# A change to a kernel

A Trainium2 kernel in raw Bass. Each change is traced through the code before it is run; then its result is given, and at the end why.

## The inputs

From the reference program:

~~~python
D_MODEL = 1024
BATCH = 1
SEQ = 128
DEPTH = 2
DEC_BATCH = 1
DEC_SEQ = 256
PAST_LEN = 128
GRID_W = 64
N_EVEN = (DEPTH + 1) // 2
N_ODD = DEPTH // 2
H_A = 4
DK_A = D_MODEL // 16
DV_A = D_MODEL // 8
GK_RANK = 16
GATE_TEMP = 16.0
H_B = 4
DK_B = D_MODEL // 16
DV_B = D_MODEL // 8
CHUNK = 64
REC_SIZES = (H_A * DK_A, H_A * DK_A, H_A * DV_A, H_A * DV_A, H_B * DK_B, H_B * DK_B, H_B * DV_B, H_B * DV_B, 2 * GK_RANK, 4 * H_B)
REC_IN = sum(REC_SIZES)
REC_OUT = H_A * DV_A + H_B * DV_B
HY_ORDER = 2
HY_EMB = 33
HY_BANDS = (HY_EMB - 1) // 2
HY_FFN = 64
HY_TARGET = 1e-2
HY_FAST_PCT = 0.3
HY_SLOW_PCT = 1.5
HY_MAX_DECAY = abs(math.log(HY_TARGET)) / HY_FAST_PCT
HY_MIN_DECAY = abs(math.log(HY_TARGET)) / HY_SLOW_PCT
N_GROUPS = 4
EXP_PER_GROUP = 4
N_EXPERTS = N_GROUPS * EXP_PER_GROUP
TOP_K = 2
D_EXPERT = D_MODEL // 2
N_MOD = 6
POS_THETA = 10000.0
EPS = 1e-6
kernel_name = 'hybrid_prefix_diffusion_gla_mlstm_hyena_hmoe'
~~~

The reference program's inputs, by name, type and shape:

~~~text
x_prompt: float32 [1, 128, 1024]
x_sample: float32 [1, 256, 1024]
state_gla: float32 [1, 1, 2, 4, 64, 128]
state_mlstm_c: float32 [1, 1, 2, 4, 64, 128]
state_mlstm_n: float32 [1, 1, 2, 4, 64]
state_mlstm_m: float32 [1, 1, 2, 4]
c: float32 [1, 1024]
c_ctx: float32 [1024]
norm1_w: float32 [2, 1024]
norm2_w: float32 [2, 1024]
norm_f_w: float32 [1024]
ada_w: float32 [2, 1024, 6144]
ada_b: float32 [2, 6144]
rec_w_in: float32 [1, 1024, 3120]
gla_gk_w: float32 [1, 2, 16, 256]
gla_gk_b: float32 [1, 2, 256]
mlstm_gate_b: float32 [1, 2, 2, 4]
gla_norm_w: float32 [1, 128]
mlstm_norm_w: float32 [1, 128]
rec_w_out: float32 [1, 1024, 1024]
hy_w_in: float32 [1, 1024, 3072]
hy_conv_w: float32 [1, 3, 3072]
hy_f_w1: float32 [1, 33, 64]
hy_f_b1: float32 [1, 64]
hy_f_freq1: float32 [1, 64]
hy_f_w2: float32 [1, 64, 64]
hy_f_b2: float32 [1, 64]
hy_f_freq2: float32 [1, 64]
hy_f_w3: float32 [1, 64, 4096]
hy_f_bias: float32 [1, 2, 1024]
hy_w_out: float32 [1, 1024, 1024]
moe_w_group: float32 [2, 1024, 4]
moe_b_group: float32 [2, 4]
moe_w_router: float32 [2, 1024, 16]
moe_b_router: float32 [2, 16]
moe_w_gate: float32 [2, 16, 1024, 512]
moe_w_up: float32 [2, 16, 1024, 512]
moe_w_down: float32 [2, 16, 512, 1024]
~~~

## The kernel

This version passes the check below. Parts that the changes do not touch are left out, as marked.

~~~python
import math
from contextlib import ExitStack
import numpy as np
import concourse.bass as bass
from concourse import mybir
F32 = mybir.dt.float32
U32 = mybir.dt.uint32
I32 = mybir.dt.int32
ALU = mybir.AluOpType
ACT = mybir.ActivationFunctionType
AX = mybir.AxisListType
P = 128
D = 1024
DC = D // P
LP, LS = 128, 256
T = LP + LS
NT = T // P
SEQS = [(0, LP), (LP, T)]
H = 4
DK, DV = 64, 128
RANK = 16
NMOD = 6
NG, EPG = 4, 4
NE = NG * EPG
CAP, CAP2 = 96, 64
NTILE = CAP // 32
FIXED = 3
RANKS = NE - FIXED
HALF = RANKS // 2
RANK_AT = [None] * FIXED + [0, 6, 1, 7, 2, 8, 3, 9, 4, 10, 5, 11, 12]
CAPS = [CAP if r is None or r < HALF else CAP2 for r in RANK_AT]
BASES = [p * CAP if r is None else FIXED * CAP + r * CAP - max(r - HALF, 0) * (CAP - CAP2) for p, r in enumerate(RANK_AT)]
ROWS = sum(CAPS)
TILES = [c // 32 for c in CAPS]
# ... lines 35 to 38 left out
DE = D // 2
EPS = 1e-6
RING = 6
SLOT = 4096
# ... lines 43 to 46 left out
def tables():
# ... lines 48 to 56 left out
    def half(t, L):
# ... lines 58 to 67 left out
        return np.linspace(np.float32(a), np.float32(b), n, dtype=np.float32)
# ... lines 69 to 86 left out
def build(nc, A, O):
    ctx = ExitStack()
    with ctx:
# ... lines 90 to 92 left out
        def S(name):
            if name not in semaphores:
                semaphores[name] = ctx.enter_context(nc.semaphore(name))
            return semaphores[name]
        ring = sb("ring", [P, RING, SLOT])
        xT = sb("xT", [P, DC, T])
        uT = sb("uT", [P, DC, T])
        tc_ = sb("tab_common", [P, 3 * P + NT + 4 + NE])
        ident, strict, iota = tc_[:, 0:P], tc_[:, P:2 * P], tc_[:, 2 * P:3 * P]
# ... lines 102 to 116 left out
        WORK = 19716
        work = sb("work", [P, WORK])
# ... lines 119 to 126 left out
            def get(self, n, high=False, parts=P):
                if high:
                    a, self.high = self.high, self.high + n
                    assert self.high <= 2 * SLOT, self.high
                    return ring[0:parts, 4:6, :].rearrange("p a b -> p (a b)")[:, a:a + n]
                a, self.at = self.at, self.at + n
                assert self.at <= WORK, self.at
                return work[0:parts, a:a + n]
# ... lines 135 to 137 left out
        def claim(key, bank=None, keep=()):
            if bank is None:
                while turn[0] % 8 in keep:
                    turn[0] += 1
                bank = turn[0] % 8
                turn[0] += 1
            bank_uses[bank] += 1
            jobs[key] = (bank, bank_uses[bank])
            return bank
        bank_full = [S(f"bank{b}_full") for b in range(8)]
        bank_free = [S(f"bank{b}_free") for b in range(8)]
        def bank(key):
            return ps[jobs[key][0]]
        def opened(eng, key):
            b, use = jobs[key]
            if use > 1:
                eng.wait_ge(bank_free[b], use - 1)
        def full(eng, key):
            b, use = jobs[key]
            eng.wait_ge(bank_full[b], use)
        def done(ins, key):
            ins.then_inc(bank_full[jobs[key][0]], 1)
        def free(ins, key):
            ins.then_inc(bank_free[jobs[key][0]], 1)
# ... lines 162 to 220 left out
        for m in range(DC):
            claim(("ro", m), m % 6)
            if m == 2:
                claim("f1", 5)
# ... lines 225 to 230 stand in the diff
            claim(("rtt", l), 1)
            for j in range(NT):
# ... lines 233 to 235 left out
            for p in range(NE):
                for h in range(2):
# ... lines 238 to 243 stand in the diff
                    claim((l, p, "HT", i), 2 + par)
                    claim((l, p, "Y", i), 4 + par)
# ... lines 246 to 251 left out
                    claim(("K", 0, q), n)
            for j in range(NT):
# ... lines 254 to 261 stand in the diff
                for n in range(2 * NT):
                    claim(("filt", 1) + divmod(n, 2), (1, 2, 3, 6, 4, 5)[n])
# ... lines 264 to 290 left out
        slot_uses = [0] * RING
# ... lines 292 to 294 left out
        def add_load(key, slot, src, last, wait=None):
            slot_uses[slot] += 1
            loads[key] = (slot, slot_uses[slot], 0)
            order.append(("load", slot, src, last, wait))
# ... lines 299 to 310 left out
        for n, slot in enumerate((4, 5, 0, 1)):
# ... lines 312 to 320 left out
        for j, slot in zip((0, 1, 2, 3, 8, 9, 10, 11), (2, 3, 0, 1) * 2):
            add_ada(1, j, slot)
        for j in range(2):
            add_load(("ro", j), 2 + j, cols(A["rec_w_out"][0], j), ("ro", 4 * j + 3))
# ... lines 325 to 331 stand in the diff
        HIN_SLOT = (3, 4, 1, 2, 3, 4)
        add_load("w3", 0, A["hy_f_w3"][0], ("filt", 3, NT - 1, 1))
# ... lines 334 to 339 left out
        moe_base[1] = list(slot_uses)
        add_moe(1)
        def loaded(eng, key):
            slot, use, _ = loads[key]
            eng.wait_ge(S(f"slot{slot}_loaded"), 16 * use)
            return ring[:, slot, :]
        def moe_src(l, kind, e):
            if kind < 2:
                w = (A["moe_w_gate"], A["moe_w_up"])[kind]
                return w[l, e].rearrange("(p k) n -> p k n", p=P)
            return A["moe_w_down"][l, e].rearrange("(k p) n -> p k n", p=P)
# ... lines 351 to 357 left out
        a.at = 0
        B_ = a.get(4 * T).rearrange("p (m t) -> p m t", m=4)
# ... lines 360 to 402 left out
        a.at = 0
        stage = a.get(2 * NT * D)
        utok = a.get(NT * D).rearrange("p (j d) -> p j d", j=NT)
        ug = a.get(2 * D).rearrange("p (u d) -> p u d", u=2)
        a.at = 18436
        lg = a.get(NT * 20).rearrange("p (j c) -> p j c", j=NT)
        R4 = [a.get(NT * 4).rearrange("p (j c) -> p j c", j=NT) for _ in range(12)]
        R1 = [a.get(NT) for _ in range(10)]
        R5 = [a.get(NT * 5).rearrange("p (j c) -> p j c", j=NT) for _ in range(2)]
        R16 = [a.get(NT * 16).rearrange("p (j c) -> p j c", j=NT) for _ in range(4)]
# ... lines 413 to 418 stand in the diff
        diag = a.get(2 * D).rearrange("p (v m n) -> p v m n", v=2, m=DC)
        a.at = 9216
        shift_bc = a.get(2 * D).rearrange("p (v d) -> p v d", v=2)
        a.at = 3072
        wrm = a.get(2 * DC * 32).rearrange("p (v k c) -> p v k c", v=2, k=DC)
        rkey, small, base, step_ = (a.get(NE) for _ in range(4))
# ... lines 425 to 432 stand in the diff
        sg = b.get(2 * P).rearrange("p (u n) -> p u n", u=2)
        hh = b.get(2 * P).rearrange("p (u n) -> p u n", u=2)
        hT = b.get(2 * P).rearrange("p (u n) -> p u n", u=2)
        ysb = b.get(2 * NTILE * 256).rearrange("p (u i n) -> p u i n", u=2, i=NTILE)
        assert b.at <= 2 * NT * D
        b = Arena()
        xov = b.get(D).rearrange("p (k s) -> p k s", k=DC)
# ... lines 440 to 454 stand in the diff
        x1_tok = a.get(NT * D).rearrange("p (j d) -> p j d", j=NT)
# ... lines 456 to 465 left out
        assert a.at == 18436
# ... lines 467 to 469 left out
        Kf = [ring[:, slot, 0:6 * 512].rearrange("p (q n) -> p q n", q=6) for slot in (5, 1)]
        Fo = ring[:, 1, 3072:4096].rearrange("p (r n) -> p r n", r=2)
        Fs = ring[:, 3, 0:2048].rearrange("p (g r n) -> p g r n", g=2, r=2)
        Pr = ring[:, 3, 2048:4096].rearrange("p (g r n) -> p g r n", g=2, r=2)
# ... lines 474 to 480 left out
        def bc(ap, shape):
            return ap.to_broadcast(shape)
# ... lines 483 to 489 left out
        def u_ready(eng, name, m):
            eng.wait_ge(S("u_chunks"), UMODS.index(name) * DC + m + 1)
        def add_shift(eng, name, m):
            l, part = MODV[name]
            eng.wait_ge(S("xn"), UMODS.index(name) * DC + m + 1)
            for q, (a0, a1) in enumerate(SEQS):
                out, src, b_ = uT[:, m, a0:a1], squares[name][:, m, a0:a1], mod(l, part, m, q)
                ins = eng.activation(out, src, ACT.Identity, bias=b_)
            ins.then_inc(S("u_chunks"), 1)
        def evacuated(eng, key):
            b, use = jobs[key]
            eng.wait_ge(bank_free[b], use)
# ... lines 502 to 508 left out
        def _(sp):
            slot_last = [None] * RING
            def load(item):
                _, slot, src, last, _ = item
# ... lines 513 to 523 left out
                sp.dma_start(dst, src).then_inc(S(f"slot{slot}_loaded"), 16)
                slot_last[slot] = last
            def moe_loads(l):
                def load_part(kind, e, u):
                    k = 8 if kind < 2 else 4
                    sp.dma_start(ring[:, 3 * u + kind, :].rearrange("p (k n) -> p k n", k=k),
                                 moe_src(l, kind, e)).then_inc(S(f"slot{3 * u + kind}_loaded"), 16)
                def store(p):
                    u, n = p % 2, TILES[p]
                    for i in range(n):
                        evacuated(sp, (l, p, "Y", i))
                    dst = y_dram[BASES[p]:BASES[p] + CAPS[p], :].rearrange("(i t) (q n) -> q t i n", t=32, q=4)
                    for q in range(4):
                        sp.dma_start(dst[q], ysb[32 * q:32 * q + 32, u, 0:n, :]).then_inc(S(f"y{u}_stored"), 16)
                def expert_at(p):
                    if RANK_AT[p] is None:
                        return p
                    return sp.value_load(turns[0:1, RANK_AT[p]:RANK_AT[p] + 1], min_val=FIXED, max_val=NE - 1)
# ... lines 542 to 562 stand in the diff
                            full(sp, ("num", NT - 1, 1, 1))
                            full(sp, "shw")
                            sp.wait_ge(S("states_stored"), 16 * 14)
                        elif slot < 4 and slot_last[slot][0] == "ada_halves":
                            sp.wait_ge(S("ada_halves"), slot_last[slot][1])
                        elif slot < 4:
# ... lines 569 to 583 stand in the diff
                for slot in (0, 1, 3, 4):
                    slot_last[slot] = l
                for item in ahead[l]:
                    load(item)
# ... lines 588 to 594 stand in the diff
            def overflow_sp(l):
# ... lines 596 to 601 stand in the diff
                        with sp.Fori(0, NE) as e:
                            n = e + NE * c
                            sp.wait_ge(S(f"over{l}_y_stored"), 16 * n + 16)
                            sp.dma_start(ug[:, 0, :], x_dram[ROWS:, :].rearrange("(e s) d -> e s d", s=P)[e + c * NE]).then_inc(S(f"over{l}_rows"), 16)
                            for kind in range(3):
                                k = 8 if kind < 2 else 4
                                sp.dma_start(ring[:, 1 + kind, :].rearrange("p (k n) -> p k n", k=k),
                                             moe_src(l, kind, e)).then_inc(S(f"over{l}_loaded"), 16)
                            sp.wait_ge(S(f"over{l}_y"), n + 1)
                            sp.dma_start(y_dram[ROWS:, :].rearrange("(e s) d -> e s d", s=P)[e + c * NE],
                                         yov).then_inc(S(f"over{l}_y_stored"), 16)
# ... lines 613 to 624 left out
            for j in range(NT):
                sp.wait_ge(S("out_rows"), j + 1)
                dst = O[0][0] if j == 0 else O[1][0, (j - 1) * P:j * P, :]
                sp.dma_start(dst, x_out[:, j, :]).then_inc(S("y_out_stored"), 16)
            sp.wait_ge(S("y_out_stored"), 16 * NT)
        @block.gpsimd
        def _(pool):
# ... lines 632 to 642 left out
            base = w_in.shape[2] - 16
            pool.dma_start(wg[:, :, 0:32], w_in[:, :, base - 32:base]).then_inc(S("wg_loaded"), 16)
            for q in range(4):
                typ, d = q // 2, q % 2
                pool.dma_start(wg[:, :, 32 + 32 * q:36 + 32 * q],
                               w_in[:, :, base + 8 * d + 4 * typ:base + 8 * d + 4 * typ + 4]).then_inc(S("wg_loaded"), 16)
# ... lines 649 to 675 left out
            for a0, p_, n in ((0, P, ROWS // P), (ROWS // P * P, ROWS % P, 1)):
                pool.dma_start(x_dram[a0:a0 + p_ * n, :].rearrange("(p a) (h n) -> p (a h) n", p=p_, n=512),
                               bc(zeros[0:p_].unsqueeze(1), [p_, 2 * n, 512])).then_inc(S("x_rows_cleared"), 16)
# ... lines 679 to 690 left out
            for l in range(2):
                for q in range(2):
                    pool.tensor_tensor(shw_in[:, :, 2 * l + q, :], wr[:, :, l, :],
                                       bc(ada[:, l, 3 * DC:4 * DC, q:q + 1], [P, DC, NG + NE]), ALU.mult).then_inc(S("shift_terms"), 1)
# ... lines 695 to 698 left out
            for d in range(2):
# ... lines 700 to 703 left out
                at = (LP - 1, 0)[d]
                pool.wait_ge(S("m_rows"), 1)
                pool.dma_start(O[5][0, 0, d].rearrange("(h o) -> h o", o=1), g36[32 * d:32 * d + 4, 2, at:at + 1]).then_inc(S("states_stored"), 16)
# ... lines 707 to 714 left out
            ):
                pool.dma_start(dst, src).then_inc(S("hy_small_loaded"), 16)
# ... lines 717 to 733 left out
            def moe(l):
# ... lines 735 to 737 left out
                for n, j in enumerate(BY_ROWS):
                    pool.wait_ge(S("u_rows"), NT * l + n + 1)
                    for q in range(2):
                        pool.indirect_dma_start(x_dram, bass.IndirectOffsetOnAxis(ap=ridx[:, j, q:q + 1], axis=0),
                                                utok[:, j, :], None).then_inc(S("x_rows_stored"), 16)
                pool.wait_ge(S("x_rows_stored"), 16 * 2 * NT * (l + 1))
                for p in range(1, NE):
                    u, n = p % 2, CAPS[p]
                    if p >= 2:
# ... lines 747 to 758 stand in the diff
                    for n in range(2 * NE * OVF):
                        pool.dma_start(x_dram[ROWS + 64 * n:ROWS + 64 * n + 64, :].rearrange("p (h n) -> p h n", h=2),
                                       bc(zeros[0:64].unsqueeze(1), [64, 2, 512])).then_inc(S(f"over{l}_cleared"), 16)
                    pool.wait_ge(S(f"over{l}_cleared"), 16 * 2 * NE * OVF)
                    for j in range(NT):
                        for q in range(2):
                            pool.indirect_dma_start(x_dram, bass.IndirectOffsetOnAxis(ap=ridx[:, j, q:q + 1], axis=0),
                                                    utok[:, j, :], None).then_inc(S(f"over{l}_scattered"), 16)
# ... lines 767 to 770 left out
                with pool.Else():
                    token_rows(y_dram[0:ROWS, :])
# ... lines 773 to 775 left out
            for st in range(4):
                pool.wait_ge(S("cross"), st + 1)
                pool.tensor_tensor(Pr[:, :, 0, :], Pr[:, :, 0, :], Pi[:, :, 1, :], ALU.subtract).then_inc(S("y_re"), 1)
                pool.wait_ge(S("y_re"), st + 1)
                pool.wait_ge(S("y_im"), st + 1)
                pool.tensor_tensor(Fs[:, 1, :, :], Pr[:, 0, :, :], Pr[:, 1, :, :], ALU.subtract).then_inc(S("z_odd"), 1)
                for q in (4, 5):
                    evacuated(pool, ("F", st, q))
                pool.tensor_tensor(Yp[:, 0, :], Yp[:, 0, :], Yq[:, 1, :], ALU.subtract).then_inc(S("y_prompt"), 1)
# ... lines 785 to 793 left out
            for v in range(2):
                pool.tensor_tensor(gate_bc[:, v, :], gate_bc[:, v, :], nf_bc, ALU.add).then_inc(S("mod_rows_ready"), 1)
# ... lines 796 to 799 left out
        def _(act):
            nchain = [0]
            def chain(ins):
                nchain[0] += 1
                ins.then_inc(S("act_chain"), 1)
                act.wait_ge(S("act_chain"), nchain[0])
# ... lines 806 to 815 left out
            ):
                act.dma_start(dst, src).then_inc(S("vec_rows_loaded"), 16)
# ... lines 818 to 899 left out
            act.copy(atok, bank("mtok")[:, 0:108].rearrange("p (j c) -> p j c", j=NT)).then_inc(S("atok"), 1)
# ... lines 901 to 949 left out
            def first_rows(j):
                act.wait_ge(S(f"token_rows_{j}"), 32)
                act.activation(cmb[:, 0, j, :], cmb[:, 0, j, :], ACT.Copy, scale=R1[4][:, j:j + 1]).then_inc(S("y_first"), 1)
            def moe(l):
# ... lines 954 to 982 left out
                def rows_out(p, i):
                    full(act, (l, p, "Y", i))
                    if i == 0 and p // 2 + l:
                        act.wait_ge(S(f"y{p % 2}_stored"), 64 * (p // 2 + l * (NE // 2)))
# ... lines 987 to 989 left out
                free(act.copy(xg[:, 0, 4:8, 0:CAPS[0]],
                              bank((l, 0, "X", 1))[:, 0:4 * CAP].rearrange("p (k s) -> p k s", k=4)[:, :, 0:CAPS[0]]), (l, 0, "X", 1))
                for i in range(TILES[0]):
                    silu(0, i)
                for i in range(TILES[0] - 1):
                    rows_out(0, i)
                rows_in(1)
                for p in range(1, NE):
                    for i in range(TILES[p]):
# ... lines 999 to 1001 left out
                        else:
                            rows_out(p - 1, TILES[p - 1] - 1)
                        if i == 0 and p < NE - 1:
                            rows_in(p + 1)
                        if i == 1 and l == 1 and p in KEEP_AT:
# ... lines 1007 to 1012 stand in the diff
                with act.If(over > CAP):
                    with act.Fori(0, NE * OVF) as n:
                        act.wait_ge(S(f"over{l}_x"), n + 1)
                        act.copy(xov[:, 0:4, :], ps[0][:].rearrange("p (k s) -> p k s", k=4)).then_inc(S(f"over{l}_xcopy"), 1)
# ... lines 1017 to 1019 left out
                        act.copy(yov[:, 0:512], ps[5][:]).then_inc(S(f"over{l}_ya"), 1)
# ... lines 1021 to 1069 left out
            for j in range(NT):
                act.wait_ge(S("final_rows"), j + 2)
# ... lines 1072 to 1075 left out
        def _(v):
            nchain = [0]
            def chain(ins):
                nchain[0] += 1
                ins.then_inc(S("dve_chain"), 1)
                v.wait_ge(S("dve_chain"), nchain[0])
# ... lines 1082 to 1091 left out
            def ada_cols(l, pair):
                key = ("adac", l, pair)
                at = V_ADA + l * NMOD * DC + 2 * DC * pair
# ... lines 1095 to 1099 left out
            def gains(name):
                l, part = MODV[name]
                evacuated(v, ("adac", l, (part + 1) // 2))
                if name != "rec":
                    v.wait_ge(S("xn"), UMODS.index(name) * DC)
# ... lines 1105 to 1108 left out
                v.wait_ge(S("mA_ready"), UMODS.index(name) + 1)
# ... lines 1110 to 1164 left out
            for m in range(4):
                for a0, a1 in SEQS:
                    src, dst = B_[:, m, a0:a1], gt[:, m, a0:a1]
                    if m >= 2:
                        src, dst = src[:, ::-1], dst[:, ::-1]
# ... lines 1170 to 1180 left out
            v.tensor_tensor(gt.rearrange("p m (j t) -> p (m j) t", j=NT), gt.rearrange("p m (j t) -> p (m j) t", j=NT),
                            bc(refs.rearrange("p m j -> p (m j)").unsqueeze(2), [P, 4 * NT, P]),
                            ALU.subtract).then_inc(S("gla_diff"), 1)
# ... lines 1184 to 1206 left out
            v.tensor_tensor(g36[:, 6, :], g36[:, 5, :], g36[:, 3, :], ALU.subtract).then_inc(S("m_rows"), 1)
# ... lines 1208 to 1273 left out
            for j in range(NT):
                for d in range(2):
                    for hp in range(2):
# ... lines 1277 to 1282 left out
                        for hh_ in range(2):
                            dst = hs[:, j, (2 * hp + hh_) * DV:(2 * hp + hh_ + 1) * DV]
                            src = bank(key)[:, hh_ * 129:hh_ * 129 + DV]
# ... lines 1286 to 1339 left out
            for l in range(2):
                for j in range(NT):
                    at = (2 * l + min(j, 1)) * 20
# ... lines 1343 to 1371 left out
            def first_of(out, vals, tmp, top):
                chain(v.tensor_reduce(top, vals, AX.X, ALU.max))
                chain(v.tensor_tensor(tmp, vals, bc(top.unsqueeze(2), [P, NT, 4]), ALU.is_equal))
                chain(v.tensor_tensor(tmp, tmp, bc(w4.unsqueeze(1), [P, NT, 4]), ALU.mult))
                chain(v.tensor_reduce(R1[9], tmp, AX.X, ALU.max))
                chain(v.tensor_tensor(out, tmp, bc(R1[9].unsqueeze(2), [P, NT, 4]), ALU.is_equal))
            def final_rows():
                ms, rms_, r = R1[6], R1[8], R1[7]
                def scaled(j):
                    v.wait_ge(S("head_rms"), NT + j + 1)
                    chain(v.reciprocal(r[:, j:j + 1], rms_[:, j:j + 1]))
                    v.scalar_tensor_tensor(x_out[:, j, :], x_tok[:, j, :], r[:, j:j + 1], nf_bc, ALU.mult, ALU.mult).then_inc(S("out_rows"), 1)
                v.wait_ge(S("mod_rows_ready"), 6)
                v.wait_ge(S("mod_rows_loaded"), 112)
# ... lines 1386 to 1395 stand in the diff
                    if j:
                        scaled(j - 1)
                scaled(NT - 1)
            def moe(l):
# ... lines 1400 to 1405 left out
                v.reciprocal(R1[6], R1[8]).then_inc(S("token_rstd"), 1)
                v.wait_ge(S("token_rstd"), l + 1)
                logits = bank(("rtt", l))[:, 0:96].rearrange("p (j c) -> p j c", j=NT)[:, :, 0:NG + NE]
                free(v.tensor_tensor(lg, logits, bc(R1[6].unsqueeze(2), [P, NT, NG + NE]), ALU.mult), ("rtt", l))
# ... lines 1410 to 1412 left out
                gmax, m1, m2, esum, w1, w2 = R1[:6]
# ... lines 1414 to 1430 left out
                v.tensor_tensor(R5[0][:, :, 4:5], m2.unsqueeze(2), m1.unsqueeze(2), ALU.subtract).then_inc(S("exp_in"), 1)
# ... lines 1432 to 1436 left out
                def add_shift_rows(j):
# ... lines 1438 to 1440 left out
                    v.tensor_tensor(utok[:, j, :], utok[:, j, :], shift_bc[:, min(j, 1), :], ALU.add).then_inc(S("u_rows"), 1)
# ... lines 1442 to 1470 left out
                for q, oh in ((0, o1), (1, o2)):
                    chain(v.tensor_tensor(t16, rows, oh, ALU.mult))
                    chain(v.tensor_reduce(R1[7 + q], t16, AX.X, ALU.add))
                    ins = v.tensor_copy(ridx[:, :, q:q + 1], R1[7 + q].unsqueeze(2))
# ... lines 1475 to 1480 left out
                chain(v.tensor_scalar(w1.unsqueeze(2), e5, 1.0, None, ALU.add))
                chain(v.tensor_tensor(w1, w1, esum, ALU.mult))
                chain(v.reciprocal(w1, w1))
                chain(v.tensor_tensor(w2.unsqueeze(2), w1.unsqueeze(2), e5, ALU.mult))
                rank0, expert = bc(rank[0:1].unsqueeze(1), [1, RANKS, RANKS]), bc(iota[0:1, FIXED:NE].unsqueeze(1), [1, RANKS, RANKS])
                chain(v.tensor_tensor(above[0:1], rank0, bc(iota[0:1, 0:RANKS].unsqueeze(2), [1, RANKS, RANKS]), ALU.is_equal))
# ... lines 1487 to 1489 left out
                chain(v.tensor_tensor(cnt, cnt, small, ALU.add))
# ... lines 1491 to 1496 stand in the diff
                    ins.then_inc(S("final_rows"), 1)
# ... lines 1498 to 1529 left out
                with v.If(over > CAP):
                    full(v, (l, NE - 1, "Y", TILES[NE - 1] - 1))
                    with v.Fori(0, NE * OVF) as n:
# ... lines 1533 to 1539 left out
                        v.tensor_copy(yov[:, 512:], ps[6][:]).then_inc(S(f"over{l}_y"), 1)
# ... lines 1541 to 1550 left out
                def combined(j):
                    v.wait_ge(S(f"token_rows_{j}"), 32)
# ... lines 1553 to 1574 left out
            for m in range(3 * DC):
                dst = zc[:, m % 2, :] if m < 2 * DC else x2T[:, m - 2 * DC, :]
                src = bank(("z", m))
# ... lines 1578 to 1596 left out
            for st, (c, od) in enumerate(STAGES):
                half = slice(c * 512, (c + 1) * 512)
# ... lines 1599 to 1604 left out
                v.tensor_tensor(Pi, Kgh, bc(Fs[:, :, 1:2, :], [P, 2, 2, 512]), ALU.mult).then_inc(S("cross"), 1)
# ... lines 1606 to 1634 left out
        def _(pe):
            def transposes(key, blocks):
                opened(pe, key)
                for at, src in blocks:
                    p, n = src.shape
                    ins = pe.transpose(bank(key)[0:n, at:at + p], src, ident[0:p, 0:p])
                done(ins, key)
            def accumulate(key, out, pairs):
                n = len(pairs)
                for i, (lhsT, rhs) in enumerate(pairs):
                    ins = pe.matmul(out, lhsT, rhs, start=(i == 0), stop=(i == n - 1))
                return ins
# ... lines 1647 to 1907 left out
            def first_taps(st):
                c, od = STAGES[st]
                key, at = ("hb", st), (2 * od + 1) * D + c * 512
                opened(pe, key)
                done(pe.matmul(bank(key)[64:65, :], h2T[0:64, 0:1], w3[0:64, at:at + 512], start=True, stop=True), key)
            def filters(st):
# ... lines 1914 to 1916 left out
                for j in range(NT):
                    for kind in range(2):
                        key = ("filt", st, j, kind)
                        opened(pe, key)
                        at = (2 * od + 1 - kind) * D + c * 512
# ... lines 1922 to 1934 left out
            def moe(l):
# ... lines 1936 to 1958 left out
                base = moe_base[l]
                def rows_t(p, h):
                    u, n_ = p % 2, CAPS[p]
                    key = (l, p, "X", h)
                    if h == 0:
                        pe.wait_ge(S(f"rows{u}_loaded"), 16 * (l * (NE // 2 - 1 + u) + p // 2 + u))
# ... lines 1965 to 1969 left out
                def gate_up(p, i, half):
                    u = p % 2
                    key = (l, p, "GU", i)
                    if half == 0:
                        if i == 0:
                            for h in range(2):
                                evacuated(pe, (l, p, "X", h))
                            for n in range(3 * u, 3 * u + 2):
                                pe.wait_ge(S(f"slot{n}_loaded"), 16 * (base[n] + 1 + p // 2))
                        opened(pe, key)
                    for k in range(4 * half, 4 * half + 4):
                        for q in range(4):
                            at = k * DE + q * P
                            ins = pe.matmul(bank(key)[32 * q:32 * q + 32, 0:2 * P].rearrange("p (a n) -> p a n", a=2),
                                            xg[:, u, k, 32 * i:32 * i + 32], ring[:, 3 * u:3 * u + 2, at:at + P],
                                            start=(k == 0), stop=(k == DC - 1))
                    if half == 1:
                        done(ins, key)
                def hidden_t(p, i):
                    key = (l, p, "HT", i)
                    opened(pe, key)
                    evacuated(pe, (l, p, "GU", i))
# ... lines 1992 to 2007 stand in the diff
                pe.wait_ge(S("first_slots"), l + 1)
                for h in range(2):
                    opened(pe, (l, 0, "X", h))
                for n, j in enumerate(BY_ROWS):
                    pe.wait_ge(S("u_rows"), NT * l + n + 1)
                    for h in range(2):
                        key = (l, 0, "X", h)
                        for q in range(4):
                            k = 4 * h + q
                            ins = pe.matmul(bank(key)[:, q * CAP:(q + 1) * CAP], utok[:, j, k * P:(k + 1) * P], oh0[:, j, :],
                                            start=(n == 0 and q == 0), stop=(n == NT - 1 and q == 3))
                        if n == NT - 1:
                            done(ins, key)
# ... lines 2021 to 2032 left out
                for p in range(1, NE):
                    for i in range(TILES[p]):
                        late = (p, i - 1) if i else (p - 1, TILES[p - 1] - 1)
# ... lines 2036 to 2041 left out
                        if i == 1 and l == 1 and p in KEEP_AT:
# ... lines 2043 to 2048 stand in the diff
                    first_taps(0)
                hidden_t(NE - 1, TILES[NE - 1] - 1)
                down(NE - 1, TILES[NE - 1] - 1)
                pe.wait_ge(S("overflow_flag"), l + 1)
                over = pe.value_load(flag[0:1, 0:1], min_val=0, max_val=T + CAP - CAP2)
                with pe.If(over > CAP):
                    for i in range(TILES[NE - 1]):
                        evacuated(pe, (l, NE - 1, "Y", i))
                    with pe.Fori(0, NE * OVF) as n:
# ... lines 2058 to 2062 left out
                        for kind in range(2):
                            pe.wait_ge(S(f"over{l}_loaded"), 48 * n + 48)
                            w = ring[:, 1 + kind, :].rearrange("p (k n) -> p k n", k=DC)
                            ins = accumulate(None, ps[2 + kind][:], [(xov[:, k, :], w[:, k, :]) for k in range(DC)])
# ... lines 2067 to 2084 left out
                def sumsq_block(j):
# ... lines 2086 to 2091 left out
                    done(ins, key)
                if l == 0:
# ... lines 2094 to 2104 left out
                    for j in range(NT):
                        sumsq_block(j)
# ... lines 2107 to 2119 stand in the diff
                z = zc[:, m % 2, :]
                sample = z[:, P:T].rearrange("p (t h) -> p h t", h=2)
# ... lines 2122 to 2210 left out
~~~

## The check

Each version is built for the chip and then run in the instruction-level simulator with its race detector on. The run must end, and the outputs must be finite and agree with the reference within bounds. A version can fail by a data race, a semaphore race, a deadlock, NaN or inf, wrong values, a read of memory that it has not written, or a refusal by the build. The simulator fills memory that was never written with NaN and refuses most reads of bytes that still belong to an earlier tile. The race detector takes semaphore waits and drains, with what follows from them, as order. Queue order serves between TensorE's matmuls and transposes, except in the row-tile case below; on another engine it does not order a compute instruction's write after an earlier compute instruction's read, whatever the distance. It also counts as data races, when nothing orders them, two engines on one PSUM bank and 32-partition quadrant, reads included; two matmuls from different row tiles of one tiling mode into one bank and quadrant; and two Pool instructions in which different Q7 cores both read or both write the same 16 partitions, the cores being counted from each operand's start partition. A wait on an engine's compute instruction covers its earlier compute instructions. Most reads of SBUF or PSUM bytes last written under another tensor's name are refused, padding included.

## Change 1, to the kernel above

~~~diff
--- before.py
+++ after.py
@@ -225,6 +225,7 @@
             if m == 5:
                 claim("f2", 1)
         KEEP_AT = list(range(8, 14))
+        PICK_AT = [4, 5, 6]
         BY_ROWS = (2, 0, 1)
         K_ORDER = [(4, 5, 0, 1, 2, 3)] + [tuple(range(6))] * 3
         def claim_moe(l):
@@ -238,6 +239,8 @@
                     claim((l, p, "X", h), 6 + h)
                 if l == 1 and p - 1 in KEEP_AT:
                     claim(("xk", KEEP_AT.index(p - 1)), 6)
+                if l == 1 and p - 1 in PICK_AT:
+                    claim(("pick", PICK_AT.index(p - 1)), 6)
                 for i in range(TILES[p]):
                     par = (FIRST[p] + i) % 2
                     claim((l, p, "GU", i), par)
@@ -254,8 +257,9 @@
                 for hf in range(2):
                     if l == 0:
                         claim(("yT", l, j, hf), (0, 1, 2, 3, 6, 7)[2 * j + hf])
-                    else:
-                        claim(("cb", l, j, hf), 2 * j + hf)
+                for q in range(4):
+                    if l == 1:
+                        claim(("cb", j, q), 4 * (j % 2) + q)
             if l == 0:
                 for j in range(NT):
                     claim(("ss", "hy", j), (4, 5, 0)[j])
@@ -325,7 +329,7 @@
         def add_moe(l):
             order.append(("moe", l, [slot_uses[s] for s in range(RING)]))
             for s in range(RING):
-                slot_uses[s] += NE // 2 - (s == 5)
+                slot_uses[s] += {2: 6, 5: 5}.get(s, NE // 2)
         moe_base = {}
         moe_base[0] = list(slot_uses)
         add_moe(0)
@@ -413,6 +417,8 @@
         mask4, pos4 = (a.get(4 * NE).rearrange("p (j c) -> p j c", j=4) for _ in range(2))
         ridx = a.get(NT * 2).bitcast(U32).rearrange("p (j c) -> p j c", j=NT)
         cmax = a.get(2)
+        gidx = a.get(NT * 2).bitcast(U32).rearrange("p (j c) -> p j c", j=NT)
+        here, wl, slot = (a.get(2 * NT).rearrange("p (q j) -> p q j", q=2) for _ in range(3))
         rts = a.get(2 * P, parts=96)
         oh0 = a.get(NT * CAP).rearrange("p (j s) -> p j s", j=NT)
         a.at = 3840
@@ -425,8 +431,7 @@
         rank = a.get(RANKS)
         above = a.get(RANKS * RANKS).rearrange("p (e f) -> p e f", e=RANKS)
         assert a.at <= 3840
-        extra = [[uT.rearrange("p k t -> p (k t)")[:, k * D:(k + 1) * D] for k in range(3)] + [work[:, 11264:11264 + D]],
-                 [work[:, 11264 + k * D:11264 + (k + 1) * D] for k in range(4)]]
+        extra = [uT.rearrange("p k t -> p (k t)")[:, k * D:(k + 1) * D] for k in range(3)] + [work[:, 11264:11264 + D]]
         shift_in = work[:, 2 * NT * D:3 * NT * D].rearrange("p (v d) -> p v d", v=3)
         b = Arena()
         xg = b.get(2 * DC * CAP).rearrange("p (u k s) -> p u k s", u=2, k=DC)
@@ -440,15 +445,18 @@
         sov = b.get(DE)
         hov = b.get(DE)
         hovT = b.get(DE)
-        yov = b.get(D)
+        yov = utok[:, 0, :]
         assert b.at <= 2 * NT * D
-        x_out = utok
+        x_out = work[:, 0:NT * D].rearrange("p (j d) -> p j d", j=NT)
         x_tok = work[:, 12288:12288 + NT * D].rearrange("p (j d) -> p j d", j=NT)
         gate_bc = work[:, 15360:15360 + 2 * D].rearrange("p (v d) -> p v d", v=2)
         nf_bc = work[:, 17408:17408 + D]
-        mix_w = uT[:, 0:2, :].rearrange("p k t -> p (k t)").rearrange("p (q n) -> p q n", q=2 * NT)
+        mix_w = work[:, 5376:5376 + 2 * NT * P].rearrange("p (q n) -> p q n", q=2 * NT)
+        pick = work[:, 3840:3840 + NT * 2 * P].rearrange("p (j i t) -> p j i t", j=NT, i=2)
+        pick_rows = work[:, 4608:4608 + NT * 2 * P].rearrange("p (j n) -> p j n", j=NT)
         spent = xT.rearrange("p k t -> p (k t)").rearrange("p (j d) -> p j d", j=NT)
         cmb = work[:, 0:2 * NT * D].rearrange("p (c j d) -> p c j d", c=2, j=NT)
+        last_rows = [utok, uT.rearrange("p k t -> p (k t)").rearrange("p (j d) -> p j d", j=NT)]
         a = Arena()
         hsq = work[:, 2 * NT * D:3 * NT * D].rearrange("p (k t) -> p k t", k=DC)
         v_tok = a.get(NT * D).rearrange("p (j d) -> p j d", j=NT)
@@ -542,21 +550,21 @@
                 def step(p):
                     u = p % 2
                     e = expert_at(p + 2)
-                    after = expert_at(p + 3) if p < 2 else e
+                    after = expert_at(p + 3) if p + 3 < NE else None
                     full(sp, (l, p, "GU", TILES[p] - 1))
                     load_part(0, e, u)
                     load_part(1, e, u)
-                    if p != 2:
+                    if p + 3 < NE:
                         full(sp, (l, p, "Y", TILES[p] - 1))
-                        load_part(2, after, u if p < 2 else 1 - u)
+                        if p % 3 == 2:
+                            load_extra(after)
+                        else:
+                            load_part(2, after, p % 3)
                     store(p)
-                def load_extra():
-                    if l == 0:
-                        src = moe_src(0, 2, 2)
-                        sp.dma_start(uT.rearrange("p k t -> p (k t)").rearrange("p (k n) -> p k n", k=3), src[:, 0:3, :]).then_inc(S("extra_loaded"), 16)
-                        sp.dma_start(extra[0][3], src[:, 3, :]).then_inc(S("extra_loaded"), 16)
-                    else:
-                        sp.dma_start(work[:, 11264:11264 + 4 * D].rearrange("p (k n) -> p k n", k=4), moe_src(1, 2, 2)).then_inc(S("extra_loaded"), 16)
+                def load_extra(e):
+                    src = moe_src(l, 2, e)
+                    sp.dma_start(uT.rearrange("p k t -> p (k t)").rearrange("p (k n) -> p k n", k=3), src[:, 0:3, :]).then_inc(S("extra_loaded"), 16)
+                    sp.dma_start(extra[3], src[:, 3, :]).then_inc(S("extra_loaded"), 16)
                 if l == 0:
                     for slot in (0, 1, 4, 5, 2, 3):
                         if slot == 4:
@@ -569,15 +577,15 @@
                             full(sp, slot_last[slot])
                         slot_last[slot] = None
                         load_part(slot % 3, slot // 3, slot // 3)
-                    load_extra()
+                    load_extra(2)
                 else:
                     full(sp, ("inv", 3, 3))
                     for slot in (1, 3, 4, 5):
                         load_part(slot % 3, slot // 3, slot // 3)
-                    load_extra()
                     for slot, m in ((2, 3), (0, DC - 1)):
                         full(sp, ("ho", m))
                         load_part(slot % 3, 0, 0)
+                    load_extra(2)
                 sp.wait_ge(S("turns_known"), l + 1)
                 for p in range(NE - 2):
                     step(p)
@@ -588,7 +596,8 @@
                     for n in range(4):
                         sp.dma_start(ring[64:65, 0, n * D:(n + 1) * D], A["hy_f_bias"][0, n // 2:n // 2 + 1, :]).then_inc(S("w3_row_loaded"), 16)
                 store(NE - 2)
-                store(NE - 1)
+                if l == 0:
+                    store(NE - 1)
                 overflow_sp(l)
                 for j in range(NT):
                     sp.wait_ge(S(f"token_rows_{j}"), 32 * (l + 1))
@@ -596,6 +605,8 @@
                 sp.wait_ge(S("overflow_flag"), l + 1)
                 over = sp.value_load(flag[0:1, 0:1], min_val=0, max_val=T + CAP - CAP2)
                 with sp.If(over > CAP):
+                    for i in range(TILES[NE - 1]):
+                        evacuated(sp, (l, NE - 1, "Y", i))
                     sp.nop().then_inc(S(f"over{l}_y_stored"), 16)
                     sp.wait_ge(S(f"over{l}_x_ready"), 1)
                     for c in range(OVF):
@@ -747,12 +758,14 @@
                         full(pool, (l, p - 2, "X", 1))
                     pool.dma_start(ug[0:n, u, :], x_dram[BASES[p]:BASES[p] + n, :]).then_inc(S(f"rows{u}_loaded"), 16)
                 def token_rows(written):
+                    if l == 1:
+                        pool.wait_ge(S("final_rows"), 1)
                     for u in range(2):
-                        pool.wait_ge(S(f"y{u}_stored"), 4 * 16 * (NE // 2) * (l + 1))
+                        pool.wait_ge(S(f"y{u}_stored"), 4 * 16 * (NE // 2 * (l + 1) - u * l))
                     for j in range(NT):
                         for q in range(2):
-                            pool.indirect_dma_start(cmb[:, q, j, :], None, written,
-                                                    bass.IndirectOffsetOnAxis(ap=ridx[:, j, q:q + 1], axis=0)).then_inc(S(f"token_rows_{j}"), 16)
+                            pool.indirect_dma_start((cmb[:, q, j, :], last_rows[q][:, j, :])[l], None, written,
+                                                    bass.IndirectOffsetOnAxis(ap=(ridx, gidx)[l][:, j, q:q + 1], axis=0)).then_inc(S(f"token_rows_{j}"), 16)
                 pool.wait_ge(S("overflow_flag"), l + 1)
                 over = pool.value_load(flag[0:1, 0:1], min_val=0, max_val=T + CAP - CAP2)
                 with pool.If(over > CAP):
@@ -1007,6 +1020,10 @@
                             n = KEEP_AT.index(p)
                             full(act, ("xk", n))
                             free(act.copy(x_tok[:, n // 2, n % 2 * 512:(n % 2 + 1) * 512], bank(("xk", n))[:]), ("xk", n))
+                        if i == 1 and l == 1 and p in PICK_AT:
+                            n = PICK_AT.index(p)
+                            full(act, ("pick", n))
+                            free(act.copy(pick[:, n, :, :], bank(("pick", n))[:, 0:2 * P].rearrange("p (i t) -> p i t", i=2)), ("pick", n))
                 rows_out(NE - 1, TILES[NE - 1] - 1)
                 act.wait_ge(S("overflow_flag"), l + 1)
                 over = act.value_load(flag[0:1, 0:1], min_val=0, max_val=T + CAP - CAP2)
@@ -1386,10 +1403,10 @@
                 for n in range(2 * NT):
                     evacuated(v, ("xk", n))
                 for j in range(NT):
-                    for hf in range(2):
-                        key, half = ("cb", 1, j, hf), slice(hf * 512, (hf + 1) * 512)
+                    for q in range(4):
+                        key, half = ("cb", j, q), slice(q * 256, (q + 1) * 256)
                         full(v, key)
-                        free(v.tensor_tensor(x_out[:, j, half], bank(key)[:], gate_bc[:, min(j, 1), half], ALU.mult), key)
+                        free(v.tensor_tensor(x_out[:, j, half], bank(key)[:, 0:256], gate_bc[:, min(j, 1), half], ALU.mult), key)
                         evacuated(v, key)
                         ins = v.tensor_tensor(x_tok[:, j, half], x_tok[:, j, half], x_out[:, j, half], ALU.add)
                     ins.then_inc(S("final_rows"), 1)
@@ -1491,6 +1508,23 @@
                 chain(v.tensor_reduce(cmax[:, 0:1], cnt, AX.X, ALU.max))
                 v.tensor_copy(flag, cmax[:, 0:1]).then_inc(S("overflow_flag"), 1)
                 if l == 1:
+                    at2 = (R1[7], R1[8])
+                    for q in range(2):
+                        chain(v.tensor_scalar(here[:, q, :], at2[q], float(BASES[NE - 1]), None, ALU.is_ge))
+                        chain(v.tensor_scalar(slot[:, q, :], at2[q], float(ROWS), None, ALU.is_ge))
+                        chain(v.tensor_tensor(here[:, q, :], here[:, q, :], slot[:, q, :], ALU.subtract))
+                        chain(v.tensor_tensor(wl[:, q, :], (w1, w2)[q], here[:, q, :], ALU.mult))
+                        chain(v.tensor_tensor((w1, w2)[q], (w1, w2)[q], wl[:, q, :], ALU.subtract))
+                        chain(v.scalar_tensor_tensor(slot[:, q, :], at2[q], -float(BASES[NE - 1]), here[:, q, :], ALU.add, ALU.mult))
+                        chain(v.tensor_tensor(here[:, q, :], at2[q], here[:, q, :], ALU.mult))
+                        chain(v.tensor_tensor(at2[q], at2[q], here[:, q, :], ALU.subtract))
+                        v.tensor_copy(gidx[:, :, q:q + 1], at2[q].unsqueeze(2))
+                    chain(v.tensor_tensor(slot[:, 0, :], slot[:, 0, :], slot[:, 1, :], ALU.add))
+                    chain(v.tensor_tensor(wl[:, 0, :], wl[:, 0, :], wl[:, 1, :], ALU.add))
+                    local = bc(iota[:, 0:2 * 32].rearrange("p (i s) -> p i s", i=2).unsqueeze(2), [P, 2, 4, 32])
+                    for j in range(NT):
+                        v.tensor_scalar(pick_rows[:, j, :].rearrange("p (i q s) -> p i q s", i=2, q=4), local,
+                                        slot[:, 0, j:j + 1], wl[:, 0, j:j + 1], ALU.is_equal, ALU.mult)
                     for j in range(NT):
                         v.tensor_scalar(mix_w[:, 2 * j, :], ident, w1[:, j:j + 1], None, ALU.mult)
                         ins = v.tensor_scalar(mix_w[:, 2 * j + 1, :], ident, w2[:, j:j + 1], None, ALU.mult)
@@ -1992,16 +2026,16 @@
                     done(pe.transpose(bank(key)[:, 0:P], hh[:, (FIRST[p] + i) % 2, :], ident), key)
                 def down(p, i):
                     key = (l, p, "Y", i)
-                    n = 3 * (p % 2) + 2 if p < 2 else 5 - 3 * (p % 2)
-                    if i == 0 and p == 2:
-                        pe.wait_ge(S("extra_loaded"), (32, 48)[l])
+                    n = (2, 5, None)[p % 3]
+                    if i == 0 and n is None:
+                        pe.wait_ge(S("extra_loaded"), 32 * (5 * l + p // 3 + 1))
                     elif i == 0:
-                        pe.wait_ge(S(f"slot{n}_loaded"), 16 * (base[n] + max(1, (p + 1) // 2)))
+                        pe.wait_ge(S(f"slot{n}_loaded"), 16 * (base[n] + 1 + p // 3))
                     evacuated(pe, (l, p, "HT", i))
                     opened(pe, key)
                     for k in range(4):
                         for q in range(4):
-                            w = extra[l][k] if p == 2 else ring[:, n, k * D:(k + 1) * D]
+                            w = extra[k] if n is None else ring[:, n, k * D:(k + 1) * D]
                             ins = pe.matmul(bank(key)[32 * q:32 * q + 32, 0:256], hT[:, (FIRST[p] + i) % 2, 32 * k:32 * k + 32],
                                             w[:, q * 256:(q + 1) * 256], start=(k == 0), stop=(k == 3))
                     done(ins, key)
@@ -2043,6 +2077,10 @@
                             n = KEEP_AT.index(p)
                             j = n // 2
                             transposes(("xk", n), [(m * P, xT[:, 4 * (n % 2) + m, j * P:(j + 1) * P]) for m in range(4)])
+                        if i == 1 and l == 1 and p in PICK_AT:
+                            n = PICK_AT.index(p)
+                            pe.wait_ge(S("final_rows"), 1)
+                            transposes(("pick", n), [(t * P, pick_rows[:, n, t * P:(t + 1) * P]) for t in range(2)])
                 if l == 0:
                     loaded(pe, "w3")
                     pe.wait_ge(S("sin_out"), 2)
@@ -2107,13 +2145,31 @@
                     filters(1)
                     return
                 if l == 1:
-                    pe.wait_ge(S("final_rows"), 1)
                     for j in range(NT):
+                        evacuated(pe, ("pick", j))
+                    for i in range(2):
+                        evacuated(pe, (l, NE - 1, "Y", i))
+                    def last_expert(j):
+                        for i in range(2):
+                            for q in range(4):
+                                key = ("cb", j, q)
+                                if i == 0:
+                                    opened(pe, key)
+                                pe.matmul(bank(key)[:, 0:256], pick[32 * q:32 * q + 32, j, i, :],
+                                          ysb[32 * q:32 * q + 32, (NE - 1) % 2, i, :], start=(i == 0), stop=False)
+                    def others(j):
                         pe.wait_ge(S(f"token_rows_{j}"), 32 * (l + 1))
-                        for hf in range(2):
-                            key = ("cb", l, j, hf)
-                            opened(pe, key)
-                            done(accumulate(key, bank(key)[:], [(mix_w[:, 2 * j + c, :], cmb[:, c, j, hf * 512:(hf + 1) * 512]) for c in range(2)]), key)
+                        for q in range(4):
+                            for c in range(2):
+                                ins = pe.matmul(bank(("cb", j, q))[:, 0:256], mix_w[:, 2 * j + c, :],
+                                                last_rows[c][:, j, q * 256:(q + 1) * 256], start=False, stop=(c == 1))
+                            done(ins, ("cb", j, q))
+                    last_expert(0)
+                    last_expert(1)
+                    others(0)
+                    others(1)
+                    last_expert(2)
+                    others(2)
             moe(0)
             def zt(m):
                 evacuated(pe, ("z", m))
~~~

### Trace

1. Hunks in order.
   - Claims: `PICK_AT = [4, 5, 6]`; `("pick", n)` goes on bank 6; twelve `("cb", j, q)` go on bank 4*(j%2)+q.
   - Slot counts: slot 2 gets 6 loads per layer, slot 5 gets 5.
   - Arena: new `gidx`, `here`, `wl`, `slot`. `extra` becomes one place, `yov` moves to utok, `x_out` to work[0:3072]. `mix_w` moves to 5376, `pick` is at 3840, `pick_rows` at 4608, and `last_rows` is utok plus uT.
   - SP: down weights rotate over slot 2, slot 5 and extra. Layer 1 no longer stores the last expert, and the overflow branch gains waits.
   - Pool: gathers use `gidx` and `last_rows`, with new counts.
   - ACT: copies `pick`. DVE: quarter-width combine and the index arithmetic.
   - PE: down waits, pick transposes, `last_expert` and `others`.

2. Space. From 18436: lg 60, R4 144, R1 30, R5 30, R16 192 reach 18892. mask4 and pos4 add 128, ridx 6, cmax 2: 19028. The new arrays add 6 + 18: 19052. rts 256 and oh0 288 end at 19596, or 78384 bytes, against `WORK` 19716, or 78864. It fits, and `work` itself does not grow.

3. Does `pick` at 3840 touch the expert buffers? Arena b: xg 1536, sg, hh, hT 768, ysb 1536, which ends at 3840 exactly. pick is 3840–4608, pick_rows 4608–5376, mix_w 5376–6144, and utok starts at 6144. No overlap there.

4. `diag` covers 3840–5888, so DVE's new writes land on it. Its readers are in left-out lines. Printed: `add_shift_rows` is defined ahead of the `ridx` copies and the new block follows the overflow flag. Whether its last call precedes the new block is not shown, so no fault can be rested on it.

5. Down weight counts. Slot 2 serves p = 0,3,…,15 (6) and slot 5 serves 1,4,…,13 (5), matching `{2: 6, 5: 5}`. PE waits base+1+p//3: p=0 gives +1, p=15 gives +6, p=13 gives +5. Extra: p=2 in layer 0 waits 32, p=14 waits 160, p=2 in layer 1 waits 192. Each load posts two DMAs of 16, so every wait needs the full total issued so far.

6. SP steps. p=0 loads expert 3 into slot 2 after `full(sp, (l, p, "Y", TILES[p] - 1))`; p=2 loads 5 into extra; p=11 loads 14 into extra; p=12 loads 15 into slot 2; p=13 loads only gate and up. Every overwrite of down weights follows the Y of the expert that read those bytes. No cycle appears: step p waits only on expert p.

7. Is uT free when layer 1 calls `load_extra(2)`? It now follows `full(sp, ("ho", m))` with m up to 7, the layer's last output products. mix_w, which used uT, has moved out. What the router's squares use is left out. Layer 0 already loads uT at the matching point, though that alone does not prove layer 1. work[11264:12288] is loaded later than before in layer 1, out of a range that load already covered, and x_tok starts at 12288.

8. Index arithmetic. BASES[15] = 288 + 1152 − 192 = 1248 and ROWS = 864 + 448 = 1312, so `here` marks the last expert's 64 rows. `slot` becomes (row−1248)*here, the weight moves to `wl`, and the gather row becomes 0 with mix weight 0. A token elsewhere has slot 0 and wl 0, so its pick row is zero. Row 0 of y_dram belongs to expert 0 and is stored in layer 1, so zero times it is finite. R1[7] and R1[8] still hold the rows across the printed lines; dependent steps are chained.

9. Legality of the pick tensor_scalar: iota[:,0:64] viewed [P,2,32], unsqueezed to [P,2,4,32]; output has three free dims; both pointer scalars are fp32. All in SBUF. The name `slot` is rebound in build, but the helper functions printed bind their own.

10. Bank 6 order. Claims in the loop for p=5: X(5,0), then pick 0. PE issues pick at p=4, i=1, beside the existing `xk` code; every expert has at least two tiles. ACT does `rows_in(p + 1)` at i=0 and the pick copy at i=1. PICK_AT and KEEP_AT do not meet. PE waits `final_rows` 1, which DVE posts after mix_w and thus after pick_rows. That DVE block depends on routing, not on expert 4 in any printed line.

11. Store counts. Layer 0 has 8 stores per parity, 64 each. Layer 1 has 8 even, 7 odd. Pool waits 64*16=1024 and 64*15=960, both reachable. ACT for p=15 waits 64*(7+8)=960, met by store 13.

12. utok was read by the one-hot products, the scatter and, outside the overflow branch, nothing printed later; uT was last read by down(14). `y0_stored` 1024 follows Y(14), so it covers both. gidx is covered by the Pool wait on `final_rows`. The omitted store leaves stale rows 1248–1311, which gidx never names.

13. last_expert data. Y places output quarter q on partitions 32q+t, and ysb keeps it. pick after transpose has partition (q s), so `pick[32 * q:32 * q + 32, j, i, :]` matches `ysb[32q…, 1, i, :]`: K=32, M=128, N=256. Both operands start at 32q, a legal row group. PE waits for all three pick copies and both Y evacuations.

14. Row tiles. Bank 4*(j%2)+q only receives row tile q in `last_expert`, so the four row tiles sit in four banks. `others` then writes the same bank with K=128. Is that a conflict across row tiles? The Trainium skill's PSUM page names different row tiles of one tiling mode as the collision; a full-array matmul is another mode. The check's wording agrees, and TensorE order then carries the sum. start is set once per bank (i=0), later matmuls add, so first_mm clears no partial sum.

15. Bank reuse for j=2: `opened` waits DVE's frees of cb(0,q). DVE needs only others(0) for those, issued before last_expert(2). No deadlock. DVE reads banks 0–3 while PE writes 4–7.

16. x_out writes 0–3072. ysb parity 1 is 3072–3840, so last_expert(2) is undisturbed. ysb parity 0 (2304–3072) was read by store 14, which Pool waited on before the rows that `full` depends on. The old expert buffers are behind `full` itself, since the PE matmul it counts comes after PE's work for expert 15.

17. Overflow: xov through hovT reach 2560 and yov sits in utok after the scatter wait; ysb parity 1 survives. SP waits for the last Y first.

18. Weighing. Counts, indices and reuse close. The riskiest new access is the mixed-mode accumulation in the cb banks, closed by one row tile per bank (`pick[32 * q:…` into `("cb", j, q)`). Residual doubt lies in unseen users of diag and uT, and in the extra value loads on SP. The forecast is that the version passes.

Verdict before the run: it passes the check (chance of passing: 73 in 100).

### Result

The version passed the check.

## Why change 1 passed

A near version failed with a data race:

~~~text
RaceCondition: Single-core race (core 0)
WRITE(work) without proper synchronization with prior op READ(work) which is PE instruction #5635, but this WRITE is only synchronized with PE instructions through #5631. The current op is SDMA packets on SWDGE queue 0 (qPoolDynamic) engines 0,1,2,3,4,5,6,7,8,9,10,11,12,13,14,15 (#117 on engine 0).
Prior Instruction I-12196 :  PE Matmult out=[dt.float32@ps0_set+49152:[[512, 32], [1, 256]]] in=[dt.float32@ring_set+12672:[[24576, 128], [4096, 2], [1, 128]], dt.float32@work_set+800:[[19716, 128], [1, 32]]] start_tensor_calc=True stop_tensor_calc=False tile_size=(128, 32) tile_position=(0, 96) 
[cut]
~~~

From that version to this one (the hunks that bear on the fault; 2 others are left out):

~~~diff
--- before.py
+++ after.py
@@ -258,6 +258,7 @@
                     if l == 0:
                         claim(("yT", l, j, hf), (0, 1, 2, 3, 6, 7)[2 * j + hf])
-                    else:
-                        claim(("cb", l, j, hf), 2 * j + hf)
+                for q in range(4):
+                    if l == 1:
+                        claim(("cb", j, q), 4 * (j % 2) + q)
             if l == 0:
                 for j in range(NT):
@@ -447,13 +448,14 @@
         yov = utok[:, 0, :]
         assert b.at <= 2 * NT * D
-        x_out = utok
+        x_out = work[:, 0:NT * D].rearrange("p (j d) -> p j d", j=NT)
         x_tok = work[:, 12288:12288 + NT * D].rearrange("p (j d) -> p j d", j=NT)
         gate_bc = work[:, 15360:15360 + 2 * D].rearrange("p (v d) -> p v d", v=2)
         nf_bc = work[:, 17408:17408 + D]
-        mix_w = work[:, 3840:3840 + 2 * NT * P].rearrange("p (q n) -> p q n", q=2 * NT)
-        pick = work[:, 4608:4608 + NT * 2 * P].rearrange("p (j i t) -> p j i t", j=NT, i=2)
-        pick_rows = work[:, 5376:5376 + NT * 2 * P].rearrange("p (j n) -> p j n", j=NT)
+        mix_w = work[:, 5376:5376 + 2 * NT * P].rearrange("p (q n) -> p q n", q=2 * NT)
+        pick = work[:, 3840:3840 + NT * 2 * P].rearrange("p (j i t) -> p j i t", j=NT, i=2)
+        pick_rows = work[:, 4608:4608 + NT * 2 * P].rearrange("p (j n) -> p j n", j=NT)
         spent = xT.rearrange("p k t -> p (k t)").rearrange("p (j d) -> p j d", j=NT)
         cmb = work[:, 0:2 * NT * D].rearrange("p (c j d) -> p c j d", c=2, j=NT)
+        last_rows = [utok, uT.rearrange("p k t -> p (k t)").rearrange("p (j d) -> p j d", j=NT)]
         a = Arena()
         hsq = work[:, 2 * NT * D:3 * NT * D].rearrange("p (k t) -> p k t", k=DC)
@@ -761,5 +765,5 @@
                     for j in range(NT):
                         for q in range(2):
-                            pool.indirect_dma_start(cmb[:, q, j, :], None, written,
+                            pool.indirect_dma_start((cmb[:, q, j, :], last_rows[q][:, j, :])[l], None, written,
                                                     bass.IndirectOffsetOnAxis(ap=(ridx, gidx)[l][:, j, q:q + 1], axis=0)).then_inc(S(f"token_rows_{j}"), 16)
                 pool.wait_ge(S("overflow_flag"), l + 1)
@@ -2146,20 +2150,25 @@
                     for i in range(2):
                         evacuated(pe, (l, NE - 1, "Y", i))
-                    for j in range(NT):
-                        for hf in range(2):
-                            key = ("cb", l, j, hf)
-                            opened(pe, key)
-                            for i in range(2):
-                                for q in range(2):
-                                    at = 32 * (2 * hf + q)
-                                    pe.matmul(bank(key)[:, q * 256:(q + 1) * 256], pick[at:at + 32, j, i, :],
-                                              ysb[at:at + 32, (NE - 1) % 2, i, :], start=(i == 0 and q == 0), stop=False)
+                    def last_expert(j):
+                        for i in range(2):
+                            for q in range(4):
+                                key = ("cb", j, q)
+                                if i == 0:
+                                    opened(pe, key)
+                                pe.matmul(bank(key)[:, 0:256], pick[32 * q:32 * q + 32, j, i, :],
+                                          ysb[32 * q:32 * q + 32, (NE - 1) % 2, i, :], start=(i == 0), stop=False)
+                    def others(j):
                         pe.wait_ge(S(f"token_rows_{j}"), 32 * (l + 1))
-                        for hf in range(2):
-                            key = ("cb", l, j, hf)
+                        for q in range(4):
                             for c in range(2):
-                                ins = pe.matmul(bank(key)[:], mix_w[:, 2 * j + c, :], cmb[:, c, j, hf * 512:(hf + 1) * 512],
-                                                start=False, stop=(c == 1))
-                            done(ins, key)
+                                ins = pe.matmul(bank(("cb", j, q))[:, 0:256], mix_w[:, 2 * j + c, :],
+                                                last_rows[c][:, j, q * 256:(q + 1) * 256], start=False, stop=(c == 1))
+                            done(ins, ("cb", j, q))
+                    last_expert(0)
+                    last_expert(1)
+                    others(0)
+                    others(1)
+                    last_expert(2)
+                    others(2)
             moe(0)
             def zt(m):
~~~

The weak place is layer 1's gather. Pool now waits for only 15 odd-parity stores (64 × 15 = 960), because `if l == 0:` drops the last expert's store. The gather may therefore start while expert 15 still computes. The passing version sends those rows to `last_rows`, that is `utok` and `uT`, whose earlier printed readers outside the overflow branch end by expert 14, which `y0_stored` at 1024 covers.

The near version gathered into `cmb`, work[0:6144], which covers `xg`. Its message names a PE read at work 800: 768 (u = 1) + 32, so k = 0, i = 1, with ring 12672 = 3 × 4096 + 384, so q = 3. That is an odd expert's gate-up matmul, likely expert 15's. PE was synchronized only through #5631, and q = 3 at #5635 fits four unordered matmuls. `cmb` also covered `ysb`, `pick` and `mix_w` there. In the kernel before the change, storing expert 15 and waiting for all its stores put PE's reads before the gather.

The deciding rule, from the check and the message, is that a DMA's write needs a wait or an explicit drain that covers an engine's earlier read of the same bytes. The near version also put two row tiles in one bank; one bank per q removes that, which the check and the PSUM page forbid. No run shows it.

The trace in hindsight. Steps 11 and 12 decide it: the waits 1024 and 960 recount, and the new gather targets `utok` and `uT` are free by then. The trace did not say outright that expert 15 still runs beside the gather, and step 18 called the mixed row-tile banks the riskiest access; step 14 closes those correctly. Steps 4 and 7 rested on left-out lines for the last use of `diag` and of `uT`. The pass settles both doubts for the simulated schedule, but not for the chip, and it does not exercise the overflow branch unless these inputs take it.

To carry over. When a change drops the last store that a gather waited for, list every buffer the last producer still reads or writes, and check the gather's destination against each of them.
